# A change to a kernel

A Trainium2 kernel in raw Bass. Each change is traced through the code before it is run; then its result is given, and at the end why.

## The inputs

From the reference program:

~~~python
D_MODEL = 1024
BATCH = 1
SEQ = 512
DEPTH = 2
GRID_W = 64
CTX_LEN = 256
MLA_HEADS = 8
QK_NOPE = 64
QK_ROPE = 32
V_HEAD = 64
Q_LORA = 384
KV_LORA = 256
AXIS_ROPE = QK_ROPE // 2
ROPE_BASE = 10000.0
Q_BLOCK = 128
FNET_GROUPS = 4
FNET_GROUP_W = 64
FNET_W = FNET_GROUPS * FNET_GROUP_W
HYENA_W = 256
HYENA_CONV = 3
FILTER_EMB = 33
FILTER_ORDER = 64
DECAY_TARGET = 1e-2
FAST_DECAY_PCT = 0.3
SLOW_DECAY_PCT = 1.5
MLA_W = MLA_HEADS * V_HEAD
MIX_W = MLA_W + FNET_W + HYENA_W
OFF_Q = 0
OFF_KV = OFF_Q + Q_LORA
OFF_KR = OFF_KV + KV_LORA
OFF_F = OFF_KR + QK_ROPE
OFF_H = OFF_F + FNET_W
IN_W = OFF_H + 3 * HYENA_W
D_FF = 4 * D_MODEL
N_MOD = 6
EPS = 1e-6
N_MIXERS = 2
N_A_LAYERS = (DEPTH + 1) // 2
N_B_LAYERS = DEPTH // 2
HG_EXPAND = 128
HG_HEADS = D_MODEL // HG_EXPAND
HG_KDIM = HG_EXPAND
HG_VDIM = D_MODEL // HG_HEADS
HG_CHUNK = 32
ATT_HEAD_DIM = 128
ATT_HEADS = D_MODEL // ATT_HEAD_DIM
DILATED_GROUPS = ((128, 1), (512, 4), (2048, 16))
ROPE_THETA = 500000.0
def setup_inputs(seed=0):
    out = dict(first_inputs(seed))
    for name, value in second_inputs(seed + 1).items():
        if name != "x":
            out[name + "_2"] = value
    return out
def setup_inputs(seed=0):
    import zlib
    import numpy as np
    out = dict(_drawn_inputs(seed))
    spreads = {}
    factors = {'ctx': 3.389,
     'norm1_g': 2.864,
     'q_norm_g': 8.0,
     'kv_norm_g': 7.142,
     'hy_conv_b': 8.0,
     'hy_b1': 8.0,
     'hy_freq': 8.0,
     'hy_b2': 8.0}
    for name, (base, spread) in spreads.items():
        noise = np.random.default_rng([zlib.crc32(name.encode()), seed]).standard_normal(out[name].shape)
        drawn = base * np.exp(spread * noise) if base else spread * noise
        out[name] = jnp.asarray(drawn.astype(out[name].dtype))
    for name, factor in factors.items():
        out[name] = (out[name] * factor).astype(out[name].dtype)
    return out
~~~

## The kernel

This version passes the check below. Parts that the changes do not touch are left out, as marked.

~~~python
import itertools
import math
from contextlib import ExitStack, contextmanager
import numpy as np
import concourse.bass as bass
from concourse import mybir
F32 = mybir.dt.float32
F32R = mybir.dt.float32r
I32 = mybir.dt.int32
ALU = mybir.AluOpType
ACT = mybir.ActivationFunctionType
AX = mybir.AxisListType.X
P = 128
D = 1024
KD = D // P
LX, LC = 512, 256
T = LX + LC
X_COLS, C_COLS = (0, LX), (LX, T)
DEPTH = 2
EPS = 1e-6
HEADS, NOPE, ROPE, VDIM = 8, 64, 32, 64
# ... lines 22 to 36 left out
HALVES = ((0, LX // 2), (LX // 2, LX))
# ... lines 38 to 48 left out
    def __init__(self, nc, name, step=1):
        self.sem = nc.alloc_semaphore(name)
        self.step, self.start, self.sent = step, 0, 0
        self.turn = None
# ... lines 53 to 56 left out
    def at(self, n):
        value = (self.start + n) * self.step
        return value if self.turn is None else value + self.turn[0] * (self.turn[1] * self.step)
# ... lines 60 to 89 left out
        self.acc = signal("acc", "accumulated")
# ... lines 91 to 132 left out
        before = list(self.named)
# ... lines 134 to 142 left out
        before = {s: s.start for s in self.all()}
# ... lines 144 to 156 left out
class Split:
    def __init__(self, ctx, nc, name, shape):
        self.hi = ctx.enter_context(nc.sbuf_tensor(name + "_hi", shape, F32R))
        self.lo = ctx.enter_context(nc.sbuf_tensor(name + "_lo", shape, F32R))
        self.parts = (self.hi, self.lo)
class SplitAt:
    def __init__(self, nc, name, shape, at):
        size = 4 * shape[1] * shape[2]
        self.hi = nc.alloc_sbuf_tensor_at(name + "_hi", shape, F32R, offset=at)
        self.lo = nc.alloc_sbuf_tensor_at(name + "_lo", shape, F32R, offset=at + size)
        self.parts = (self.hi, self.lo)
class Side:
    def __init__(self, w, s, c0, n, bias):
        self.w, self.s, self.c0, self.n, self.bias = w, s, c0, n, bias
class Unit:
    def __init__(self, src, kt, n, jobs):
        self.src, self.kt, self.n, self.jobs = src, kt, n, jobs
# ... lines 174 to 180 left out
class Job:
    def __init__(self, w, a, acts, kt, m, n, engine, evac, kind="keep", hidden=None, dst=None, needs=(),
                 after=(), weights_first=True, square=None, where=None, make=None, taken=None, unit=None,
                 ready=None):
        self.where = where
        self.unit, self.ready = unit, ready or {}
        self.make, self.taken = make, taken
        self.w, self.a, self.acts, self.kt, self.m, self.n = w, a, acts, kt, m, n
# ... lines 189 to 194 stand in the diff
BEFORE = -2
def weave(main, sides):
    ahead = [[next(side, None), side] for side in sides]
    for at in itertools.chain((BEFORE,), main):
        for s in ahead:
            while s[0] is not None and s[0] <= at:
                s[0] = next(s[1], None)
    for s in ahead:
        while s[0] is not None:
            s[0] = next(s[1], None)
class Thread:
    def tensor(self, pe):
        yield from ()
    def scalar(self, act):
        yield from ()
    def vector(self, dve):
        yield from ()
# ... lines 212 to 215 left out
class Region:
    def __init__(self, S, M, slots, banks):
        self.S, self.M, self.slots, self.banks = S, M, slots, banks
        self.jobs, self.units, self.sides, self.taken = [], [], [], {}
        self.landed, self.loaded = [0] * RING, M.loaded
        M.loaded = 0
        self.held, self.slot_turn = {}, -1
        self.group_of = {}
        self.count = {"act": 0, "dve": 0}
        self.halved, self.n_wide, self.n_sums, self.last_sums = {}, 0, 0, None
        self.n_split = self.n_square = self.turn = self.norms = self.norm_batches = self.posts = self.blocks_split = 0
# ... lines 227 to 271 left out
        jobs[0].ready = needs[0]
# ... lines 273 to 278 left out
        S, M = self.S, self.M
# ... lines 280 to 287 left out
    def products(self, pe, j, k0, k1, base, share, cols=None, ready=None):
        S, M = self.S, self.M
        first = cols is None or cols[0] == 0
# ... lines 291 to 296 left out
        acc = M.ps[0:j.m, j.bank, lo:hi]
# ... lines 298 to 300 left out
        else:
            parts = [j.unit.place(t) for t in j.unit.slot]
        for k in range(k0, 0 if j.make else k1):
            for sig, n in (j.ready if ready is None else ready).get(k, ()):
                pe.wait_ge(sig.sem, sig.at(n))
# ... lines 306 to 334 left out
    def scratch(self, j):
        if j.n == LX:
            return self.M.sq[:, :, :].rearrange("p a n -> p (a n)").rearrange("p (c n) -> p c n", c=3)
        return self.M.sq[:, j.sum_nth % 2, :].rearrange("p (c n) -> p c n", c=3)
    def square_sums(self, act, j):
        S = self.S
        y, _, g, acc, fresh = j.sums
        source = self.M.ps[0:j.m, j.bank, 0:j.n] if j.engine == "act" else y
        if j.engine == "dve":
            act.wait_ge(S.by_dve.sem, S.by_dve.at(j.nth))
        if not fresh:
            both = j.n < LX and j.sum_before.n < LX
            if j.sum_nth > both:
                act.wait_ge(S["sums_added"].sem, S["sums_added"].at(j.sum_nth - both))
        dst = acc if fresh else self.scratch(j)
# ... lines 350 to 383 stand in the diff
        dve.tensor_tensor(acc[:, parts, :], acc[:, parts, :], self.scratch(j)[:, parts, :], ALU.add)\
            .then_inc(*S["sums_added"].one)
    def gpsimd(self, pool):
        S, M = self.S, self.M
        for j in self.jobs:
            if j.by_pool:
                n = j.n
                for done, added, nth, dst, i in ((S.sq_act, S.sq_add, j.square_nth, j.square[1], 0),
                                                 (S["wide_act"], S["wide_add"], j.wide_nth, j.wide[1], 1)):
# ... lines 393 to 400 stand in the diff
        landed = S.weights[u % RING]
        act.wait_ge(landed.sem, landed.at(unit.landed))
        if unit.former:
            act.wait_ge(S.acc.sem, S.acc.at(self.freed(u) + 1))
        act.activation(unit.place(unit.slot[0]), unit.place(M.ring[:, u % RING, :]), ACT.Copy).then_inc(*S.w_hi.one)
    def scalar(self, act):
        S, M = self.S, self.M
# ... lines 408 to 413 left out
        for j in self.jobs:
            m, n = j.split_nth, j.n
            if j.engine == "act" and not j.sums:
# ... lines 417 to 420 left out
                if j.kind == "relu2":
# ... lines 422 to 426 left out
                    act.activation(v2, v, ACT.Square).then_inc(*S.value.one)
                    act.wait_ge(S.value.sem, S.value.at(m + 1))
                    act.activation(j.dst(j.hidden.hi), v2, ACT.Copy).then_inc(*S.hi.one)
                else:
                    j.evac(act, acc).then_inc(*S.by_act.one)
            elif j.kind == "times":
                act.wait_ge(S.by_dve.sem, S.by_dve.at(j.nth))
                act.activation(j.dst(j.hidden.hi), M.v[:, m % 2, 0:n], ACT.Copy).then_inc(*S.hi.one)
            if j.square:
                src, dst, fresh = j.square
                act.wait_ge(S.by_dve.sem, S.by_dve.at(j.nth))
                if not fresh:
                    if j.square_nth:
                        act.wait_ge(S.sq_add.sem, S.sq_add.at(j.square_nth))
                    dst = M.sq[:, 0, 0:n]
                act.activation(dst, src, ACT.Square).then_inc(*S.sq_act.one)
            if j.wide:
                src, dst, fresh, scale = j.wide
                if not fresh:
                    if j.wide_nth:
                        act.wait_ge(S["wide_add"].sem, S["wide_add"].at(j.wide_nth))
                    dst = M.sq[:, 1, 0:n]
                act.activation(dst, src, ACT.Square, scale=scale).then_inc(*S["wide_act"].one)
# ... lines 450 to 456 left out
        S, M, unit = self.S, self.M, self.units[u]
# ... lines 458 to 460 left out
    def vector(self, dve):
        S, M = self.S, self.M
        u, halves = 1, []
# ... lines 464 to 468 left out
        for j in self.jobs:
# ... lines 470 to 474 left out
                if j.kind == "times" and m >= 2:
                    dve.wait_ge(S.lo.sem, S.lo.at(m - 1))
                j.evac(dve, M.ps[0:j.m, j.bank, 0:n]).then_inc(*S.by_dve.one)
# ... lines 478 to 484 stand in the diff
                dve.wait_ge(S.hi.sem, S.hi.at(m + 1))
                dve.tensor_tensor(j.dst(j.hidden.lo), M.v[:, m % 2, 0:n], j.dst(j.hidden.hi),
                                  ALU.subtract).then_inc(*S.lo.one)
            if j.square and not j.by_pool:
                _, dst, fresh = j.square
                dve.wait_ge(S.sq_act.sem, S.sq_act.at(j.square_nth + 1))
                if fresh:
                    dve.engine_nop().then_inc(*S.sq_add.one)
                else:
                    dve.tensor_tensor(dst, dst, M.sq[:, 0, 0:n], ALU.add).then_inc(*S.sq_add.one)
            if j.wide and not j.by_pool:
                _, dst, fresh, _ = j.wide
                dve.wait_ge(S["wide_act"].sem, S["wide_act"].at(j.wide_nth + 1))
                if fresh:
                    dve.engine_nop().then_inc(*S["wide_add"].one)
                else:
                    dve.tensor_tensor(dst, dst, M.sq[:, 1, 0:n], ALU.add).then_inc(*S["wide_add"].one)
# ... lines 502 to 505 left out
    def emit(self, nc, ahead=()):
        self.M.loaded = len(ahead)
        with self.S.stage(nc) as block:
            @block.sync
            def _(sp):
# ... lines 511 to 516 left out
            def _(pe):
                weave(self.tensor(pe), [s.tensor(pe) for s in self.sides])
            @block.scalar
            def _(act):
                weave(self.scalar(act), [s.scalar(act) for s in self.sides])
            @block.vector
            def _(dve):
                weave(self.vector(dve), [s.vector(dve) for s in self.sides])
            @block.gpsimd
            def _(pool):
                weave(self.gpsimd(pool), [s.gpsimd(pool) for s in self.sides])
class NormThread(Thread):
    SUM_BANK = 7
    def __init__(self, R, src, a, b, width, scale, bias, split, start, squares, limit, gains=0, lag=1):
        self.S, self.M, self.src, self.a, self.b, self.width = R.S, R.M, src, a, b, width
        self.scale, self.bias, self.split, self.start, self.squares = scale, bias, split, start, squares
        self.limit, self.gains, self.lag = limit, gains, lag
        self.kk = 1024 // (b - a)
        self.n_batches = KD // self.kk
        self.first, self.batch0 = R.norms, R.norm_batches
        R.norms += 1
        R.norm_batches += self.n_batches if split else 0
        R.sides.append(self)
    def needs(self):
        return {i * self.kk: [(self.S["norm_lo"], self.batch0 + i + 1)] for i in range(self.n_batches)}
    def at(self, step):
        return self.start + min(self.lag + step, self.limit)
    def batch(self, i):
        ks = slice(i * self.kk, (i + 1) * self.kk)
# ... lines 546 to 549 left out
    def tensor(self, pe):
        S, M, n = self.S, self.M, self.first
# ... lines 552 to 554 left out
        if n:
            pe.wait_ge(S["norm_ln"].sem, S["norm_ln"].at(n))
# ... lines 557 to 559 left out
        M, a, b = self.M, self.a, self.b
# ... lines 561 to 566 left out
        S = self.S
# ... lines 568 to 571 left out
    def high_parts(self, act, step, pace=0.5):
        S, a, b = self.S, self.a, self.b
        for i in range(self.n_batches):
            yield self.at(step + int(i * pace))
            ks, scr = self.batch(i)
# ... lines 577 to 585 left out
            act.activation(self.split.hi[:, ks, a:b], scr, ACT.Copy).then_inc(*S["norm_hi"].one)
    def product(self, dve, i):
        S, a, b = self.S, self.a, self.b
        ks, scr = self.batch(i)
        if self.batch0 + i >= 2:
            dve.wait_ge(S["norm_lo"].sem, S["norm_lo"].at(self.batch0 + i - 1))
        dve.tensor_tensor(scr, self.src(ks, a, b), self.spread(), ALU.mult).then_inc(*S["norm_p"].one)
    def vector(self, dve):
        S = self.S
        yield self.at(0)
        dve.wait_ge(S["norm_rstd"].sem, S["norm_rstd"].at(self.first + 1))
        yield from self.low_parts(dve, 0)
    def low_parts(self, dve, step):
        S, a, b = self.S, self.a, self.b
        self.product(dve, 0)
        self.product(dve, 1)
        for i in range(self.n_batches):
            yield self.at(step + 1 + i // 2)
            ks, scr = self.batch(i)
# ... lines 605 to 617 left out
class EntryNormThread(NormThread):
    FIRST_BANK = 6
    def __init__(self, R, sides, residual_at, *args):
        self.sides, self.wides, self.residual_at = sides, R.n_wide, residual_at
        super().__init__(R, *args)
    def turn(self):
        return self.at(0) + (0.3 if self.limit == 0 else 0)
    def tensor(self, pe):
        S, M, n, a, b = self.S, self.M, self.first, self.a, self.b
        half = a // (b - a)
        yield self.turn()
        for sig, value in ((S.sq_add, self.squares), (S["wide_add"], self.wides), (S["eps_ones"], 1)):
            pe.wait_ge(sig.sem, sig.at(value))
        pe.wait_ge(S["norm_ln"].sem, S["norm_ln"].at(n))
# ... lines 632 to 639 left out
    def scalar(self, act):
        S, M, a, b = self.S, self.M, self.a, self.b
        n, half = self.first, a // (b - a)
        rs, first = M.rs[:, a:b], M.wide[:, a:b]
# ... lines 644 to 646 left out
        act.activation(rs, M.ps[:, self.SUM_BANK, a:b], ACT.Ln, scale=1.0 / self.width, bias=M.eps_squared[:, 0:1])\
            .then_inc(*S["norm_ln"].one)
# ... lines 649 to 651 left out
        act.wait_ge(S["norm_ln"].sem, S["norm_ln"].at(n + 1))
        act.activation(rs, rs, ACT.Exp, scale=-0.5).then_inc(*S["norm_rstd"].one)
        act.wait_ge(S["entry_ln"].sem, S["entry_ln"].at(half + 1))
        act.activation(first, first, ACT.Exp, scale=-0.5).then_inc(*S["entry_rstd"].one)
        act.wait_ge(S["entry_gain"].sem, S["entry_gain"].at(1))
        yield from self.high_parts(act, 0)
    def vector(self, dve):
        S, M, a, b = self.S, self.M, self.a, self.b
        yield from super().vector(dve)
        yield self.at(8) + 1
        half = a // (b - a)
        dve.wait_ge(S["entry_rstd"].sem, S["entry_rstd"].at(half + 1))
        total, first = M.total[:, a:b], M.wide[:, a:b]
        chain(dve, S.dve, dve.scalar_tensor_tensor(total, M.ps[:, self.SUM_BANK, a:b], D * EPS * EPS, first, ALU.add,
                                                   ALU.mult))
        chain(dve, S.dve, dve.tensor_tensor(total, total, first, ALU.mult))
        dve.tensor_scalar(total, total, -D * EPS, None, ALU.add).then_inc(*S["entry_total"].one)
        for k in range(KD):
            if k % 4 == 0:
                yield self.start + self.residual_at + k // 4
            x = M.x[:, k, a:b]
# ... lines 673 to 681 stand in the diff
    def spread(self):
# ... lines 683 to 701 stand in the diff
        yield self.at(1)
        act.preload_act_table_set("natural_log_exp_and_others")
        self.rstd(act, self.SUM_BANK, S["norm_sum"], S["norm_ln"], S["norm_rstd"], self.first)
        if self.last:
            return
        act.wait_ge(S["post_mean"].sem, S["post_mean"].at(n + 1))
        act.activation(t, t, ACT.Ln, scale=1.0 / self.width, bias=M.eps[:, 0:1]).then_inc(*S["post_ln"].one)
        act.wait_ge(S["post_ln"].sem, S["post_ln"].at(n + 1))
        act.activation(t, t, ACT.Exp, scale=-0.5).then_inc(*S["post_rstd"].one)
        yield from self.high_parts(act, 2, 1)
    def mean(self, dve):
# ... lines 713 to 719 stand in the diff
        chain(dve, S.dve, dve.tensor_tensor(t, square, root, ALU.mult))
        chain(dve, S.dve, dve.scalar_tensor_tensor(t, cross, 2.0, t, ALU.mult, ALU.add))
        chain(dve, S.dve, dve.tensor_tensor(t, t, root, ALU.mult))
        chain(dve, S.dve, dve.tensor_tensor(total, total, t, ALU.add))
        dve.tensor_scalar(t, total, 0.0, None, ALU.max).then_inc(*S["post_mean"].one)
    def residual(self, dve, i):
        S, M, n, a, b = self.S, self.M, self.post, self.a, self.b
        ks, scr = self.batch(i)
        root = M.rs[:, a:b].unsqueeze(1).to_broadcast([P, self.kk, b - a])
        if self.batch0:
            dve.wait_ge(S["norm_lo"].sem, S["norm_lo"].at(self.batch0 - (i == 0)))
        chain(dve, S["post_p"], dve.tensor_tensor(scr, self.y(ks, a, b), root, ALU.mult))
        x = self.src(ks, a, b)
        dve.tensor_tensor(x, x, scr, ALU.add).then_inc(*S["post_x"].one)
    def product(self, dve, i):
        S = self.S
        dve.wait_ge(S["post_x"].sem, S["post_x"].at(2 * self.post + i + 1))
# ... lines 737 to 742 stand in the diff
            for i in range(2):
                self.residual(dve, i)
            return
# ... lines 746 to 752 left out
        for i in range(self.n_batches):
            yield self.at(3 + i)
            ks, scr = self.batch(i)
            dve.wait_ge(S["norm_hi"].sem, S["norm_hi"].at(self.batch0 + i + 1))
            dve.tensor_tensor(self.split.lo[:, ks, self.a:self.b], scr, self.split.hi[:, ks, self.a:self.b],
                              ALU.subtract).then_inc(*S["norm_lo"].one)
class LeaveThread(Thread):
    def __init__(self, R, B, dst, border, half, start):
        self.R, self.S, self.M, self.tok, self.dst, self.border, self.start = R, R.S, R.M, B.tokens, dst, border, start
        self.half = half
        self.items = [(2 * half + t, kh) for kh in range(2) for t in range(2)]
        self.banks = (0, 1, 2, 3) if half else (6,) * 4
        self.former = [R.taken[b] for b in self.banks] if half else []
        self.n0 = 4 * half
        R.sides.append(self)
    def kept(self, eng, n):
        by_dve = n // 4 + (n % 4 == 3)
        for name, count in (("left_by_dve", by_dve), ("left_by_act", n - by_dve)):
            if count:
                eng.wait_ge(self.S[name].sem, self.S[name].at(count))
    def tensor(self, pe):
        S, M = self.S, self.M
        for i, ((t, kh), bank) in enumerate(zip(self.items, self.banks)):
            yield self.start + 0.5 * i
            if i in (0, 2):
                pe.wait_ge(S["post_x"].sem, S["post_x"].at(2 * self.border.post + 1 + i // 2))
# ... lines 779 to 786 left out
        S, M = self.S, self.M
# ... lines 788 to 799 left out
    def sync(self, sp):
        S = self.S
        for i, (t, kh) in enumerate(self.items):
# ... lines 803 to 805 left out
            sp.dma_start(self.dst[t][:, c], self.tok[:, t, c]).then_inc(*S.out.one)
        if self.half:
            sp.wait_ge(S.out.sem, S.out.at(8))
class SplitThread(Thread):
    def __init__(self, R, blocks, split, lo, hi, start, made=()):
        self.made = made
        self.S, self.blocks, self.split, self.lo, self.hi, self.start = R.S, blocks, split, lo, hi, start
        self.first = R.blocks_split
        R.blocks_split += len(blocks)
        R.sides.append(self)
    def needs(self):
        return {k: [(self.S["block_lo"], self.first + n + 1)] for n, (k, _) in enumerate(self.blocks)}
    def scalar(self, act):
        yield self.start
        for sig, n in self.made:
            act.wait_ge(sig.sem, sig.at(n))
        for k, block in self.blocks:
            act.activation(self.split.hi[:, k, self.lo:self.hi], block, ACT.Copy).then_inc(*self.S["block_hi"].one)
    def vector(self, dve):
        S = self.S
        yield self.start
        for n, (k, block) in enumerate(self.blocks):
            dve.wait_ge(S["block_hi"].sem, S["block_hi"].at(self.first + n + 1))
            dve.tensor_tensor(self.split.lo[:, k, self.lo:self.hi], block, self.split.hi[:, k, self.lo:self.hi],
                              ALU.subtract).then_inc(*S["block_lo"].one)
class SideThread(Thread):
    TURN_BANKS = (6, 5)
    WIDE = 512
    def __init__(self, R, plan, sw, sa, start, pitch, gains, lag=2, free=()):
        self.S, self.M, self.plan, self.sw, self.sa = R.S, R.M, plan, sw, sa
        self.gains, self.lag, self.free = gains, lag, free
        self.times, self.done = [start], [0]
        for side, _ in plan:
            self.times.append(self.times[-1] + pitch[side.n - 1])
            self.done.append(self.done[-1] + (KD - 1) * side.n)
        self.quiet = []
        R.sides += [self, SideStore(self)]
    def at(self, u, k):
        at = self.times[u] + (self.times[u + 1] - self.times[u]) * k / KD
        for a, b in self.quiet:
            at += b - a if at > a else 0
        return at
# ... lines 848 to 851 left out
    def sync(self, sp):
        S, n = self.S, 4 * len(self.plan)
        for i in range(n):
# ... lines 855 to 857 left out
            if i == 0:
                for sig, value in self.free:
                    sp.wait_ge(sig.sem, sig.at(value))
# ... lines 861 to 867 left out
    def tensor(self, pe):
        S, M = self.S, self.M
        for u, (side, _) in enumerate(self.plan):
# ... lines 871 to 874 left out
            for c in range(side.n):
                sums = self.column(u, c)
# ... lines 877 to 882 left out
        S, M = self.S, self.M
        for u, (side, _) in enumerate(self.plan):
# ... lines 885 to 905 left out
    def __init__(self, side):
        self.side = side
    def vector(self, dve):
        S, M, sides = self.side.S, self.side.M, self.side
# ... lines 910 to 927 left out
def feature_jobs(acts, kt, blocks, groups, engine, evac, m=P, k0=0, **more):
    jobs = [
        Job(lambda w, k, c=c: w[:, k, c:c + m], lambda part, k, g=g: part[:, k0 + k, g[0]:g[1]], acts, kt, m,
            g[1] - g[0], engine(b) if callable(engine) else engine,
            evac and (lambda e, acc, b=b, g=g: evac(e, acc, b, g)),
            dst=lambda t, b=b, g=g: t[:, b, g[0]:g[1]], where=(b, g), **more)
# ... lines 934 to 936 left out
def norm(nc, S, M, src, kt, width, groups, out, scale, bias=None, split=None, k0=0, add=None, summed=None):
# ... lines 938 to 940 left out
    with S.stage(nc) as block:
        @block.scalar
        def _(act):
# ... lines 944 to 955 left out
            for k in range(kt if add is None else 0):
# ... lines 957 to 959 left out
                for a, b in groups:
                    dst = M.f[:, k % 2, a - lo:b - lo] if split else out(k, a, b)
# ... lines 962 to 968 left out
        def _(dve):
# ... lines 970 to 991 left out
        def _(pe):
# ... lines 993 to 1006 left out
def load(nc, S, pairs):
    with S.stage(nc) as block:
        @block.sync
        def _(sp):
# ... lines 1011 to 1020 left out
def px_cut(io, l, c0, jobs=()):
# ... lines 1022 to 1026 left out
    for _ in range(n):
# ... lines 1028 to 1039 left out
        jobs = []
# ... lines 1041 to 1047 left out
def braid(threads):
    ahead = [[next(t, None), t] for t in threads]
    while True:
# ... lines 1051 to 1053 left out
        first = min(live, key=lambda a: a[0])
        first[0] = next(first[1], None)
def run_braided(nc, S, threads):
    with S.stage(nc, own=True) as block:
        @block.sync
        def _(sp):
            braid([t.sync(sp) for t in threads])
        @block.tensor
        def _(pe):
            braid([t.tensor(pe) for t in threads])
        @block.scalar
        def _(act):
            braid([t.scalar(act) for t in threads])
        @block.vector
        def _(dve):
            braid([t.vector(dve) for t in threads])
        @block.gpsimd
        def _(pool):
            braid([t.gpsimd(pool) for t in threads])
class BankOwners:
    def __init__(self, M):
        self.M, self.owner, self.taken = M, {}, []
    def claim(self, pe, bank, *freed):
        for sig, n in self.owner.pop(bank, ()):
# ... lines 1078 to 1084 left out
        self.nc, self.S, self.M, self.io, self.l = nc, S, M, io, l
        self.banks = BankOwners(M)
        self.last = l == DEPTH - 1
# ... lines 1088 to 1114 left out
    def __init__(self, R, M, io, last_reader=None):
        self.S, self.M, self.io, self.last_reader = R.S, M, io, last_reader
        R.sides.append(self)
    def sync(self, sp):
        S, M = self.S, self.M
# ... lines 1120 to 1125 left out
class FourierThread(Thread):
    def __init__(self, X, sb, lo, length, banks, t_in, t_ch, t_tok, before=None):
        self.X, self.lo, self.length, self.nt, self.banks = X, lo, length, length // P, banks
        self.t_in, self.t_ch, self.t_tok, self.before = t_in, t_ch, t_tok, before
        self.half = length // 2
# ... lines 1131 to 1135 left out
        at = (np_ + 1) * wide
# ... lines 1137 to 1142 left out
        X, S = self.X, self.X.S
# ... lines 1144 to 1147 left out
    def parts(self, t):
        return (0, 1) if t < self.nt // 2 else ((0, 2) if t == self.nt // 2 else (1, 2))
    def tensor(self, pe):
        X, S, M, nt = self.X, self.X.S, self.X.M, self.nt
# ... lines 1152 to 1181 left out
        S, M, n, h = self.X.S, self.X.M, self.length, self.half
# ... lines 1183 to 1208 left out
    def __init__(self, X, t_kv, t_q):
        self.X, self.t_kv, self.t_q = X, t_kv, t_q
        groups = [X_COLS] if X.last else [X_COLS, C_COLS]
        M = X.M
        self.parts = [(3, 2, KV_LORA, [X_COLS, C_COLS], lambda i: M.f[:, i, :], (4, 5), M.rs[:, :], "kv_norm_g"),
                      (0, 3, Q_LORA, groups, lambda i: X.q_squares[:, i, :], (6, 7), M.sq[:, 0, :], "q_norm_g")]
    def scalar(self, act):
        X, S, M = self.X, self.X.S, self.X.M
        yield 0.1
        for k0, n, _, groups, squares, _, _, _ in self.parts:
# ... lines 1219 to 1223 left out
        for part, (_, _, width, groups, _, banks, rs, _) in enumerate(self.parts):
# ... lines 1225 to 1228 left out
        for part, (_, _, _, groups, _, _, rs, _) in enumerate(self.parts):
# ... lines 1230 to 1233 left out
        X, S, M = self.X, self.X.S, self.X.M
        done = 0
        for part, (_, n, _, groups, squares, banks, _, _) in enumerate(self.parts):
# ... lines 1237 to 1247 left out
        X, S, M = self.X, self.X.S, self.X.M
        for part, (k0, n, _, groups, _, _, rs, gain) in enumerate(self.parts):
# ... lines 1250 to 1258 left out
    def __init__(self, X, t_in, start):
        self.X, self.t_in, self.start = X, t_in, start
    def sync(self, sp):
        X, S = self.X, self.X.S
# ... lines 1263 to 1269 left out
        X, S, M = self.X, self.X.S, self.X.M
# ... lines 1271 to 1282 left out
        X, S, M = self.X, self.X.S, self.X.M
# ... lines 1284 to 1289 left out
    def __init__(self, X, t_in, start):
        self.X, self.t_in, self.start = X, t_in, start
    def sync(self, sp):
        X, S = self.X, self.X.S
# ... lines 1294 to 1300 left out
        X, S, M = self.X, self.X.S, self.X.M
# ... lines 1302 to 1308 left out
        X, S, M = self.X, self.X.S, self.X.M
# ... lines 1310 to 1323 left out
    def __init__(self, X, start):
        self.X, self.start = X, start
    def gpsimd(self, pool):
        X, S = self.X, self.X.S
# ... lines 1328 to 1334 left out
    def __init__(self, X, head, start, banks):
        self.X, self.head, self.start, self.banks = X, head, start, banks
        self.keys = head % 2 == 0
        kept, accs = ((5, 1) if X.last else (6, 2)), ((3, 1) if X.last else (3, 2))
        before = lambda n: head // 2 * sum(n) + head % 2 * n[0]
        self.kept, self.n_kept = before(kept), kept[head % 2]
        self.accs = before(accs)
        X.heads.append(self)
    def needs(self):
        S, h = self.X.S, self.head
# ... lines 1345 to 1351 left out
        X, M, h = self.X, self.X.M, self.head
# ... lines 1353 to 1357 left out
        X, S, M, h = self.X, self.X.S, self.X.M, self.head
# ... lines 1359 to 1381 left out
        X, S, M, h = self.X, self.X.S, self.X.M, self.head
# ... lines 1383 to 1385 left out
        scale = 1.0 / math.sqrt(QK)
# ... lines 1387 to 1404 left out
        X, S, M, h = self.X, self.X.S, self.X.M, self.head
        bank, q = self.banks[0], X.q[h % 2]
        scale = 1.0 / math.sqrt(QK)
# ... lines 1408 to 1423 left out
    def __init__(self, X, t_in):
        self.X, self.t_in = X, t_in
    def sync(self, sp):
        X, S = self.X, self.X.S
# ... lines 1428 to 1432 left out
        X, S = self.X, self.X.S
# ... lines 1434 to 1437 left out
        halves = lambda c0: w[:, :, c0:c0 + ROPE].rearrange("p m (a b) -> p m a b", a=2)
        for half in range(2):
# ... lines 1440 to 1444 left out
    def __init__(self, X, start, width):
        self.X, self.start, self.width = X, start, width
        self.units = []
        for h in range(HEADS):
            self.units += [(h, i * 2 * P, 0, T) for i in range(2)] + ([] if X.last else [(h, LX, LX, LC)])
        self.n_items, self.y_bank = 2 * len(self.units), []
        self.t_ps = X.flat[:, self.T_BANK * 512:self.T_BANK * 512 + T]
    def at(self, n, inside):
        return self.start + n * self.width / 2 + inside
# ... lines 1454 to 1456 left out
        at = n % 2 * 1024
        return self.X.flat[:, at:at + self.wide(n)]
    def scores(self, pe, n):
        X, S = self.X, self.X.S
# ... lines 1461 to 1584 left out
    def __init__(self, X, sb, lo, length, t_in, t_conv, t_z, t_f, t_b, before=None):
        self.X, self.lo, self.length, self.nt, self.before = X, lo, length, length // P, before
        self.t_in, self.t_conv, self.t_z, self.t_f, self.t_b = t_in, t_conv, t_z, t_f, t_b
        self.half = length // 2
        self.ta = sb("mx_ta", [P, self.nt // 2, 2, length], 44)
        self.ti = sb("mx_ti", [P, self.nt, 2, self.half], 52)
        self.uv = sb("mx_uv", [P, 2, length], 64)
        self.zt = sb("mx_zt", [P, self.nt, HY], 60)
        self.yf = sb("mx_yf", [P, self.nt, 2, HY], 64)
        self.kf = sb("mx_kf", [P, self.nt, 2, HY], 72)
        self.z0 = before.z0 + 2 if before else 0
        self.f0 = before.f0 + before.nt if before else 0
        self.fills = {}
# ... lines 1598 to 1723 left out
    def __init__(self, X, units, start, after=None):
        self.X, self.units, self.start, self.after = X, units, start, after
# ... lines 1726 to 1793 left out
    def at(self, name, shape, n, dtype=F32):
        return self.nc.alloc_sbuf_tensor_at(name, shape, dtype, offset=self.kb(n))
SIDES_IN, SIDES_LATE = range(4, 10), range(10, 12)
SIDE_PITCH = 5.4, 5.2
def first_layer(nc, S, M, io, l, B=None):
# ... lines 1799 to 1849 left out
    with ExitStack() as ctx:
        if last:
            h, hid, slots = B.h, B.hid1, B.slots
        else:
            h = Split(ctx, nc, f"h_mix{l}", [P, KD, hi])
            hid = SplitAt(nc, f"hid{l}", [P, KD, hi], M.slab)
            scr = ctx.enter_context(nc.sbuf_tensor(f"scr{l}", [P, 2, 1024], F32))
# ... lines 1857 to 1864 left out
        else:
            sw = ctx.enter_context(nc.sbuf_tensor("side_w0", [P, 2, 2, wide], F32))
            more = ctx.enter_context(nc.sbuf_tensor("side_a0", [P, 2, wide], F32))
# ... lines 1868 to 1957 left out
    def __init__(self, R, B, io, start, free):
        self.S, self.M, self.B, self.io, self.start, self.free = R.S, R.M, B, io, start, free
        R.sides.append(self)
# ... lines 1961 to 2002 left out
    def __init__(self, R, B, n, jobs, mix, tail):
        self.R, self.S, self.M, self.B, self.n, self.jobs, self.mix, self.tail = R, R.S, R.M, B, n, jobs, mix, tail
        self.former = [R.taken[b] for b in range(3, BANKS) if n == 0 and b in R.taken]
        self.norms = R.norms
        R.sides.append(self)
# ... lines 2008 to 2196 left out
    def __init__(self, nc, M, at):
        names = ("sg", "kk", "b", "eb", "nb", "ke", "qs", "gs")
        made = [nc.alloc_sbuf_tensor_at("r_" + n, [P, LX], F32, offset=at + 2048 * i) for i, n in enumerate(names)]
        self.sg, self.kk, self.b, self.eb, self.nb, self.ke, self.qs, self.gs = (m[:, :] for m in made)
        self.st = nc.alloc_sbuf_tensor_at("r_st", [P, LX // CHUNK, P], F32, offset=at + 2048 * len(names))
        f, sq = (t[:, :, :].rearrange("p a b -> p (a b)") for t in (M.f, M.sq))
        self.sqs, self.rn, self.vf = (f[:, i * LX:(i + 1) * LX] for i in range(3))
        self.at, self.ket, self.v = (sq[:, i * LX:(i + 1) * LX] for i in range(3))
# ... lines 2205 to 2238 left out
class DilatedThread(Thread):
    STEPS, ITEMS = 6, 4
    def __init__(self, R, B, n, ends, k_jobs, following):
        self.R, self.S, self.M, self.B, self.n, self.ends, self.k_jobs = R, R.S, R.M, B, n, ends, k_jobs
        self.following = following
        self.s_ps = R.M.ps[:, 3:5, :].rearrange("p a b -> p (a b)")[:, 0:T]
        self.t_ps = R.M.ps[:, 5:7, :].rearrange("p a b -> p (a b)")[:, 0:T]
        self.y_ps = R.M.ps[:, 7, :]
        self.former = [R.taken[b] for b in range(3, BANKS) if n == 0 and b in R.taken]
        R.sides.append(self)
    def at(self, u, inside=0):
        ends = self.following if self.following else [self.ends[-1]] * self.STEPS
        return ends[u] + (0 if self.following else inside)
# ... lines 2252 to 2262 left out
    def tensor(self, pe):
# ... lines 2264 to 2266 left out
        for u in range(self.STEPS):
            yield self.at(u, 0.18 * u)
            if u >= 2:
# ... lines 2270 to 2273 left out
                tiles = [(v[:, 0, j, :], j) for j in range(4)] + [(v[:, g, i, :], 3 + g) for g in (1, 2)]
# ... lines 2275 to 2313 left out
    def vector(self, dve):
        S, M, n, base, masks = self.S, self.M, self.n, self.n * self.ITEMS, self.B.masks
        for u in range(self.STEPS):
# ... lines 2317 to 2329 left out
            if u == self.STEPS - 1:
                dve.wait_ge(S.mixed.sem, S.mixed.at(n + 1))
                dst = M.y[:, n, :].rearrange("p (m r) -> p r m", r=4)
                dve.tensor_copy(dst, self.y_ps.rearrange("p (r m) -> p r m", r=4)).then_inc(*S.stored.one)
# ... lines 2334 to 2341 left out
    def __init__(self, attended):
        self.attended = attended
# ... lines 2344 to 2348 left out
    def __init__(self, attended, third_slot_read):
        self.attended, self.third_slot_read = attended, third_slot_read
# ... lines 2351 to 2377 left out
class TableThread(Thread):
    def __init__(self, R, dst, src, start):
        self.R, self.dst, self.src, self.start, self.batches = R, dst, src, start, R.norm_batches
        R.sides.append(self)
    def sync(self, sp):
# ... lines 2383 to 2385 left out
        sp.dma_start(self.dst, self.src).then_inc(*S.landed.one)
class DilatedBuffers:
    def __init__(self, nc, at, v_at, mask_at, rot_at):
        def sb(name, shape, offset):
            return nc.alloc_sbuf_tensor_at("d_" + name, shape, F32, offset=offset)
        size = 2 * GROUPS2 * LX * 4
        self.qk = [sb(f"qk{b}", [P, 2 * GROUPS2, LX], at + b * size) for b in range(2)]
        self.vf = sb("vf", [P, 2, LX], at + 2 * size)
        self.swp = sb("swp", [ROT, 2, LX], at + 2 * size + 4096)
        self.v = [sb(f"v{b}", [P, GROUPS2, 4, P], v_at + b * 6144) for b in range(2)]
        self.masks = sb("masks", [P, 4 * LX + 2 * P], mask_at)
        self.rot = [sb(f"rot{i}", [ROT, LX], rot_at + 2048 * i) for i in range(2)]
def dilated(R, io, h, B, normed):
# ... lines 2399 to 2452 left out
    last = []
    for n, (ends, k_jobs) in enumerate(heads):
        following = heads[n + 1][0] if n + 1 < H2 else None
        if not following:
            last.append(SplitThread(R, [(b, M.y[:, b, :]) for b in range(KD - 1)], h, 0, LX, ends[-1],
# ... lines 2458 to 2462 left out
    last.append(SplitThread(R, [(KD - 1, M.y[:, KD - 1, :])], h, 0, LX, ends[-1], [(S.stored, H2)]))
    return {**last[0].needs(), **last[1].needs()}
FFN_PARTS = ((0, 3), (3, 4), (7, 4))
N_LATE = 3
def second_network(nc, S, M, io, R, B, entered):
    gx = [X_COLS]
    h, hid, mix, slots = B.h, B.hid, B.mix, B.slots
    def summed(js, gain):
# ... lines 2471 to 2477 stand in the diff
        return e.tensor_copy(M.y[:, b, g[0]:g[1]], acc)
    def add_y(e, acc, b, g):
        y = M.y[:, b, g[0]:g[1]]
        return e.tensor_tensor(y, y, acc, ALU.add)
    def out_jobs(unit, c, g, split, kt, evac, gain):
# ... lines 2483 to 2489 stand in the diff
            at = R.add(*out_jobs(units[c], c, half, split, kt, evac, gain))
        return at
    def output(l, units, split, ready, banks):
        gain = 4 * l + 1
        group = out_jobs(units[0], 0, X_COLS, split, KD, None, gain) + out_jobs(units[1], 1, HALVES[0], split, KD,
                                                                               None, gain)
# ... lines 2496 to 2510 left out
        first = border(HALVES[0], at, gain + 1, mod)
# ... lines 2512 to 2587 left out
    dst = io["out"][0].rearrange("(t p) d -> t p d", p=P)
# ... lines 2589 to 2599 left out
class Memory:
# ... lines 2601 to 2626 left out
    def fresh(self):
# ... lines 2628 to 2634 left out
class VectorThread(Thread):
# ... lines 2636 to 2666 left out
    def sync(self, sp):
        yield -6
        sp.dma_start(self.X.M.ident[:, :], self.X.io["ident"]).then_inc(*self.X.S.landing("identity_landed").one)
# ... lines 2670 to 2688 left out
def gain_products(dve, M, s, norms=(0, 1)):
    def gain(dst, m, side, g):
# ... lines 2691 to 2701 left out
class ModulationThread(Thread):
    SLOTS = 3
    WIDE = 512
    SUM_BANK, TURN_BANK = 0, 1
    def __init__(self, X, rows, start, pitch, n):
        self.X, self.rows, self.start, self.pitch, self.n = X, rows, start, pitch, n
    def at(self, u):
        return self.start + u * self.pitch
# ... lines 2710 to 2777 left out
    def __init__(self, X, start):
        self.X, self.start = X, start
# ... lines 2780 to 2798 left out
    def __init__(self, X, lb, start):
        self.X, self.lb, self.start = X, lb, start
# ... lines 2801 to 2818 left out
class EnterThread(Thread):
    BANKS = (2, 3)
    def __init__(self, X, start, pitch):
        self.X, self.start, self.pitch = X, start, pitch
        M = X.M
        self.tok = [t[:, :, :].rearrange("p a n -> p (a n)")[:, 0:D] for t in (M.f, M.sq)]
# ... lines 2825 to 2847 left out
    def square(self, t):
# ... lines 2849 to 2871 left out
    def __init__(self, nc, ctx, S, io, length):
        nt = length // P
        self.length, self.nt, self.io, self.S = length, nt, io, S
        sb = lambda name, shape: ctx.enter_context(nc.sbuf_tensor(f"{name}{length}", shape, F32))
        self.emb, self.decay = sb("emb", [EMB, length]), sb("decay", [P, nt, 2 * HY])
        self.tk = sb("tk", [P, nt, 2, length // 2])
        self.emb_landed, self.landed = S.landing(f"filter_emb_{length}"), S.landing(f"filter_tables_{length}")
# ... lines 2879 to 3015 left out
    def __init__(self, S, M, io):
        self.S, self.M, self.io, self.banks = S, M, io, BankOwners(M)
class StoredThread(Thread):
    def __init__(self, X, at, n):
        self.X, self.at, self.n = X, at, n
# ... lines 3021 to 3148 left out
~~~

## The check

Each version is built for the chip and then run in the instruction-level simulator with its race detector on. The run must end, and the outputs must be finite and agree with the reference within bounds. A version can fail by a data race, a semaphore race, a deadlock, NaN or inf, wrong values, a read of memory that it has not written, or a refusal by the build. The simulator fills memory that was never written with NaN and refuses most reads of bytes that still belong to an earlier tile.

## Change 1, to the kernel above

~~~diff
--- before.py
+++ after.py
@@ -189,6 +189,7 @@
         self.engine, self.evac, self.kind, self.hidden, self.dst = engine, evac, kind, hidden, dst
         self.needs, self.after, self.weights_first = needs, after, weights_first
         self.square, self.wide, self.sums, self.by_pool, self.slow = square, None, None, False, False
+        self.closes = False
 def cut(w, r0, r1, c0, n=UNIT, jobs=()):
     src = w[r0:r1, bass.ds(c0, n)].rearrange("(k p) n -> p k n", p=P)
     return Unit(src, (r1 - r0) // P, n, list(jobs))
@@ -350,34 +351,23 @@
         if j.engine == "act":
             act.wait_ge(S.acc.sem, S.acc.at(j.at + 1))
             act.activation(y, source, ACT.Identity, scale=g, bias=0.0).then_inc(*S["sums_act"].one)
-            act.activation(dst[:, 2, :], source, ACT.Square, scale=g)
+            weighted = act.activation(dst[:, 2, :], source, ACT.Square, scale=g)
+            if fresh:
+                weighted.then_inc(*S["sums_added"].one)
             act.activation(dst[:, 0, :], source, ACT.Square).then_inc(*S.by_act.one)
             return
-        act.activation(dst[:, 0, :], source, ACT.Square)
+        plain = act.activation(dst[:, 0, :], source, ACT.Square)
+        if fresh:
+            plain.then_inc(*S["sums_added"].one)
         if not j.sums_last:
             act.activation(dst[:, 2, :], source, ACT.Square, scale=g)
         act.activation(y, source, ACT.Identity, scale=g, bias=0.0).then_inc(*S["sums_act"].one)
-    def add_sums(self, pool, j):
-        S = self.S
-        y, x, _, acc, fresh = j.sums
-        for sig, n in j.sums_after:
-            pool.wait_ge(sig.sem, sig.at(n))
-        pool.wait_ge(S["sums_act"].sem, S["sums_act"].at(j.sum_nth + 1))
-        if fresh:
-            pool.tensor_tensor(acc[:, 1, :], y, x, ALU.mult).then_inc(*S["sums_added"].one)
-            return
-        if not j.sums_last:
-            pool.tensor_tensor(self.scratch(j)[:, 1, :], y, x, ALU.mult).then_inc(*S["sums_product"].one)
     def added_by_dve(self, j):
         return j.sums and not j.sums[4]
     def add_half(self, dve, j):
         S, acc = self.S, j.sums[3]
-        parts = slice(0, 1 if j.sums_last else 3)
-        if j.sums_last:
-            dve.wait_ge(S["sums_act"].sem, S["sums_act"].at(j.sum_nth + 1))
-        else:
-            products = sum(1 for o in self.jobs[:j.at + 1] if o.sums and not o.sums[4] and not o.sums_last)
-            dve.wait_ge(S["sums_product"].sem, S["sums_product"].at(products))
+        parts = slice(0, 1) if j.sums_last else slice(0, 3, 2)
+        dve.wait_ge(S["sums_act"].sem, S["sums_act"].at(j.sum_nth + 1))
         if j.engine == "act":
             self.wait_done(dve, j)
         dve.wait_ge(S["sums_added"].sem, S["sums_added"].at(j.sum_nth))
@@ -393,8 +383,6 @@
                     pool.wait_ge(done.sem, done.at(nth + 1))
                     pool.wait_ge(added.sem, added.at(nth))
                     pool.tensor_tensor(dst, dst, M.sq[:, i, 0:n], ALU.add).then_inc(*added.one)
-            if j.sums:
-                self.add_sums(pool, j)
         yield 0
     def high(self, act, u):
         S, M, unit = self.S, self.M, self.units[u]
@@ -478,7 +466,7 @@
             for other in halves:
                 self.add_half(dve, other)
             halves = [j] if self.added_by_dve(j) else []
-            if halves and not (j.at + 1 < len(self.jobs) and self.jobs[j.at + 1].sums):
+            if halves and (j.closes or not (j.at + 1 < len(self.jobs) and self.jobs[j.at + 1].sums)):
                 self.add_half(dve, j)
                 halves = []
             if j.kind != "keep":
@@ -673,9 +661,9 @@
             o = dve.scalar_tensor_tensor(x, x, M.col("final_norm_g", k=k), M.wide[:, a:b], ALU.mult, ALU.mult)
         o.then_inc(*S["entered"].one)
 class BorderThread(NormThread):
-    SECOND_BANK = 6
-    def __init__(self, R, y, last, *args):
-        self.y, self.last, self.sums = y, last, R.n_sums
+    CROSS_BANK = 6
+    def __init__(self, R, tiles, y, last, *args):
+        self.tiles, self.y, self.last, self.sums = tiles, y, last, R.n_sums
         self.post = R.posts
         R.posts += 1
         super().__init__(R, *args)
@@ -683,19 +671,47 @@
         return self.M.rs[:, LX:T].unsqueeze(1).to_broadcast([P, self.kk, self.b - self.a])
     def tensor(self, pe):
         S, M, n, a, b = self.S, self.M, self.post, self.a, self.b
+        if not self.last:
+            yield from self.cross_products(pe)
         yield self.start + 1.3
         pe.wait_ge(S["sums_added"].sem, S["sums_added"].at(self.sums))
         pe.wait_ge(S["norm_ln"].sem, S["norm_ln"].at(self.first))
+        if n:
+            pe.wait_ge(S["post_mean"].sem, S["post_mean"].at(n - n % 2 if self.last else n))
         pe.matmul(M.ps[:, self.SUM_BANK, 0:b - a], M.ones[:, :], M.sums[:, 0, a:b], start=True, stop=True)\
             .then_inc(*S["norm_sum"].one)
         if self.last:
             return
-        if n:
-            pe.wait_ge(S["post_mean"].sem, S["post_mean"].at(n))
-        for i in (1, 2):
-            mm = pe.matmul(M.ps[:, self.SECOND_BANK, (i - 1) * (b - a):i * (b - a)], M.ones[:, :], M.sums[:, i, a:b],
-                           start=True, stop=True)
-        mm.then_inc(*S["post_sum"].one)
+        yield self.start + 1.75
+        pe.wait_ge(S["norm_ln"].sem, S["norm_ln"].at(self.first + 1))
+        pe.matmul(M.ps[:, self.SUM_BANK, b - a:2 * (b - a)], M.ones[:, :], M.sums[:, 2, a:b], start=True, stop=True)
+        pe.wait_ge(S["cross_kept"].sem, S["cross_kept"].at(n + 1))
+        pe.matmul(M.ps[:, self.SUM_BANK, 0:b - a], M.ones[:, :], M.sums[:, 1, a:b], start=True, stop=True)\
+            .then_inc(*S["post_sum"].one)
+    def cross_products(self, pe):
+        S, M, n, a, b = self.S, self.M, self.post, self.a, self.b
+        for i, j in enumerate(self.tiles):
+            yield j.at + 0.8
+            if i == 0:
+                for sig, count in j.sums_after:
+                    pe.wait_ge(sig.sem, sig.at(count))
+                if n:
+                    pe.wait_ge(S["cross_kept"].sem, S["cross_kept"].at(n - n % 2))
+            if a and j.n < LX:
+                pe.wait_ge(S["cross_kept"].sem, S["cross_kept"].at(n))
+            pe.wait_ge(S["sums_act"].sem, S["sums_act"].at(j.sum_nth + 1))
+            k = j.where[0]
+            for c in range(a, b, P):
+                mm = pe.matmul(M.ps[:, self.CROSS_BANK, c:c + P], M.x[:, k, c:c + P], M.y[:, k, c:c + P],
+                               start=i == 0 and c == 0, stop=i == len(self.tiles) - 1, skip_group_check=True)
+        mm.then_inc(*S["cross_sum"].one)
+    def keep_cross(self, dve):
+        S, M, n, a, b = self.S, self.M, self.post, self.a, self.b
+        dve.wait_ge(S["cross_sum"].sem, S["cross_sum"].at(n + 1))
+        diagonal = M.ident[:, :].unsqueeze(1).to_broadcast([P, (b - a) // P, P])
+        dve.tensor_tensor(M.sums[:, 1, a:b].rearrange("p (i c) -> p i c", c=P),
+                          M.ps[:, self.CROSS_BANK, a:b].rearrange("p (i c) -> p i c", c=P), diagonal, ALU.mult)\
+            .then_inc(*S["cross_kept"].one)
     def scalar(self, act):
         S, M, n = self.S, self.M, self.post
         t = M.rs[:, LX:T]
@@ -713,7 +729,7 @@
         S, M, n, a, b = self.S, self.M, self.post, self.a, self.b
         w = b - a
         t, total, root = M.rs[:, LX:T], M.total[:, a:b], M.rs[:, a:b]
-        cross, square = (M.ps[:, self.SECOND_BANK, i * w:(i + 1) * w] for i in range(2))
+        cross, square = (M.ps[:, self.SUM_BANK, i * w:(i + 1) * w] for i in range(2))
         dve.wait_ge(S["post_sum"].sem, S["post_sum"].at(n + 1))
         if n:
             dve.wait_ge(S["norm_p"].sem, S["norm_p"].at(self.batch0))
@@ -737,6 +753,9 @@
         super().product(dve, i)
     def vector(self, dve):
         S, n = self.S, self.post
+        if not self.last:
+            yield self.at(0)
+            self.keep_cross(dve)
         yield self.at(1)
         dve.wait_ge(S["norm_rstd"].sem, S["norm_rstd"].at(self.first + 1))
         if self.last:
@@ -2471,7 +2490,7 @@
         for j in js:
             b, (a, e) = j.where
             j.sums = (M.y[:, b, a:e], M.x[:, b, a:e], M.gain2[:, gain, b:b + 1], M.sums[:, :, a:e], b == 0)
-            j.sums_last, j.slow = gain == 7, a > 0
+            j.sums_last, j.slow, j.gain_row = gain == 7, a > 0, gain
             j.sums_after = [(S["entered"], 2)] if gain == 1 else [(S["post_x"], gain - 1)]
         return js
     def keep_y(e, acc, b, g):
@@ -2483,7 +2502,9 @@
         engine = "act" if evac is None else "dve"
         return on(unit, summed(feature_jobs(split, kt, [(2 * c, 0), (2 * c + 1, P)], [g], engine, evac), gain))
     def border(half, at, scale=None, bias=None, limit=2 * N_LATE):
-        return BorderThread(R, lambda ks, a, b: M.y[:, ks, a:b], scale is None, lambda ks, a, b: M.x[:, ks, a:b], *half, D,
+        R.jobs[at].closes = True
+        tiles = [j for j in R.jobs if j.sums and j.gain_row == R.jobs[at].gain_row and j.where[1][0] <= half[0] < j.where[1][1]]
+        return BorderThread(R, tiles, lambda ks, a, b: M.y[:, ks, a:b], scale is None, lambda ks, a, b: M.x[:, ks, a:b], *half, D,
                             scale and (lambda k, a: M.gain2[:, scale, k:k + 1]), bias, scale and h, at, 0, limit, 0, 0)
     def late(units, split, kt, evac, half, gain):
         for c in range(4 - N_LATE, 4):
~~~

### Trace

1. The diff, hunk by hunk.
   - `Job.__init__`: adds `closes`.
   - `square_sums`: on a fresh tile, ACT itself increments `sums_added`. `add_sums` (Pool, `sums_product`) is deleted. `add_half` uses `slice(0, 3, 2)` and waits on `sums_act`.
   - `gpsimd`: the call to `add_sums` goes.
   - `vector`: an early `add_half` when `j.closes`.
   - `BorderThread`: takes `tiles`; `CROSS_BANK` is 6; PE matmuls of `M.x` against `M.y`; `keep_cross` on DVE writes `M.sums[:, 1]`; new semaphores `cross_sum` and `cross_kept`; the two other sums go into `SUM_BANK` 7.
   - `mean`: reads bank 7.
   - `vector` of the border: calls `keep_cross`.
   - `summed`, `border`: set `gain_row` and `closes`, and select `tiles`.

2. Arithmetic. `pe.matmul(... M.x[:, k, c:c + P], M.y[:, k, c:c + P])` gives, per the Trainium skill's TensorE page, lhsT.T @ rhs. That is a 128x128 token-by-token product over 128 features, accumulated over the tiles. Its diagonal is the sum of x*y per token. `keep_cross` multiplies by the identity, and the `ones` matmul adds over partitions, which leaves that diagonal broadcast to all partitions. This equals the old product summed by `ones`. In `mean`, `cross` is columns 0:w (from `sums[:, 1]`) and `square` is w:2w (from `sums[:, 2]`), matching the two new matmuls.

3. Written-bits of bank 6. Does the second half ever start its group? With a=256, `c == 0` never holds, so it has no start. The first half's i=0, c=0 matmul has start, and the PSUM page says that clears the bits of the whole 2 KiB bank. Then c=128 finds clear bits and overwrites. The second half's c=256 and 384 on its first tile also overwrite. The order of the two threads matters: tile 0 is the X_COLS tile in both lists, both yield `j.at + 0.8`, and `weave` runs sides in list order. Border 0 is created first (`first = border(HALVES[0], ...)`), so start comes first. For n=2, start waits `cross_kept` at 2; for n=3, at 3-1=2. Both halves of the previous pair are therefore read before the clear.

4. Collisions on bank 6. DVE reads 0:256 in `keep_cross` for n=0 while PE might write 256:512 of the same bank, which the PSUM page calls an error. Second-half narrow tiles wait `cross_kept` at n=1. The wide tiles were issued earlier on PE, where matmuls complete in program order, so `cross_sum` from half 0 covers them. Closed.

5. Other users of bank 6. EntryNorm's first bank is finished before `entered`, which tile 0 awaits at 2 for gain 1. The dilated `t_ps` covers banks 5 and 6. Its results reach `stored`, then the split, then the output products, before any output tile has `sums_act`. LeaveThread's bank 6 follows the last border, which has no cross product. Which banks the ordinary jobs take is in omitted lines. The old border wrote bank 6 with only a `post_mean` wait, so jobs around it had to avoid it; the new writes start several jobs earlier, at the wide tile, and the printed lines do not settle that window.

6. Reads of x and y. PE waits `sums_act` at `sum_nth + 1`, which follows the in-place or PSUM-sourced Identity that writes y. For x at gain 3 the wait is only `post_x` at 2, while each border makes two increments. Is half 1's x unordered for the wide tile? The products of that stage wait on `norm_lo` on this same PE queue, and DVE issues that low part after `product` has awaited `post_x`. The order holds through PE's own earlier waits. In the other direction, `residual` writes x after `keep_cross` awaited `cross_sum` on DVE, so PE has finished reading.

7. `sums_added`. Formerly Pool incremented on fresh tiles. With an ACT-evacuated fresh tile, the weighted square increments before the plain square finishes. `add_half` for tile 1 waits `sums_act` at 2 and `wait_done` for its own ACT job, which is later on the FIFO ACT queue, so `acc[:, 0]` is complete. With a DVE-evacuated tile, the plain square increments first, and the next tile's `sums_act` is behind the weighted one. Values: fresh takes 0 to 1, tile 1 waits 1 and gives 2, tile 7 of a half waits its own `sum_nth`. Can a fresh ACT increment of the next gain overtake DVE's last addition? ACT reaches that job only through `by_dve` or `acc`, both downstream of the border's PE wait `sums_added` at `self.sums`. No race.

8. `add_half` operands. `slice(0, 3, 2)` takes parts 0 and 2 of acc and scratch, exactly what ACT writes; part 1 of scratch is no longer written or read. In the last stage only part 0 is used. No unwritten bytes are read. `sums[:, 1]` is now written only by `keep_cross`, and PE reads it after `cross_kept` at n+1.

9. Bank 7. Norm sum goes to 0:w; ACT's Ln reads it; the next write waits `norm_ln` at first+1. Then the square goes to w:2w, the cross sum to 0:w, each with start and nothing left to accumulate. DVE reads after `post_sum`, whose increment rides on the later matmul. The next border's first write waits `post_mean` at n. The last borders n=6 and 7 wait 6 and 7-1=6; six non-last borders produce six. Entry reads of bank 7 end before `entered`. The dilated `y_ps` follows products that need border 3's `norm_lo`, hence after its mean.

10. Deadlock. DVE at job `at` runs its evacuation if the job is DVE's, adds the pending half, and with `closes` adds its own half; the additions need ACT's `sums_act`, for an ACT job also its `by_act`, and the earlier `sums_added`. Without `closes`, the last half's addition would follow `keep_cross`. `keep_cross` needs PE's cross at `at + 0.8`, which needs `sums_act` of the same tile and, in a second half, also `cross_kept` of the border before. ACT's squares need `sums_added` of earlier tiles, already issued on DVE. PE's 0.8 must lie after job j's own products. The main yields are omitted, but EntryNorm's turn at start+0.3 for `limit == 0` awaits squares counted by its caller, which suggests that an index is yielded once its job is issued. The step at +1.75 sits in the same unit interval as the old +1.3. No cycle appears.

11. Legality. `keep_cross` has one PSUM input and the identity from SBUF, both starting at partition 0, and writes SBUF. Cross outputs are 128 columns in one bank. `mean` keeps one PSUM tensor input per instruction. `M.ident` was loaded in a much earlier stage. `M.x` and `M.y` element types are in omitted lines; `Memory` is not printed, but both are used as plain tensors throughout and split elsewhere into F32R parts. The added names go through `S[...]`, as `sums_product` did. `R.jobs[at]` is a sums job if `R.add` returns the last index, which `start = at` already presumes.

12. Weighing. No printed line yields a certain fault. The riskiest new access is PE's earlier writing of bank 6 across the two halves; it is closed by `start=i == 0 and c == 0`, the `cross_kept` waits and the sides' order, with job banks as the residual doubt, a possible PSUM race, followed by a PE-order stall. The forecast is a pass.

Verdict before the run: it passes the check (chance of passing: 77 in 100).

### Result

The version passed the check. It also gave the right result on a Trainium2 chip.

## Why change 1 passed

A near version failed with a data race:

~~~text
PsumBankConflict: PSUM bank conflict (core 0): Activation READ(ps) and the earlier PE WRITE(ps) both use PSUM bank 7, partitions 0-31, and nothing orders them: the earlier instruction is PE instruction #9672 and engine Activation is only synchronized with PE instructions through #9671.
Prior Instruction I-17195 :  PE Matmult out=[dt.float32@ps_set+3840:[[4096, 128], [1, 256]]] in=[dt.float32@sums_10995_set+1024:[[1536, 128], [1, 256]], dt.float32@ones_set:[[128, 128], [1, 128]]] start_tensor_calc=True stop_tensor_calc=True tile_size=(128, 128) tile_position=(0, 0) 
[cut]
~~~

From that version to this one:

~~~diff
--- before.py
+++ after.py
@@ -678,12 +678,12 @@
         pe.wait_ge(S["norm_ln"].sem, S["norm_ln"].at(self.first))
         if n:
-            pe.wait_ge(S["post_mean"].sem, S["post_mean"].at(n))
+            pe.wait_ge(S["post_mean"].sem, S["post_mean"].at(n - n % 2 if self.last else n))
         pe.matmul(M.ps[:, self.SUM_BANK, 0:b - a], M.ones[:, :], M.sums[:, 0, a:b], start=True, stop=True)\
             .then_inc(*S["norm_sum"].one)
         if self.last:
             return
-        pe.matmul(M.ps[:, self.SUM_BANK, b - a:2 * (b - a)], M.ones[:, :], M.sums[:, 2, a:b], start=True, stop=True)
         yield self.start + 1.75
         pe.wait_ge(S["norm_ln"].sem, S["norm_ln"].at(self.first + 1))
+        pe.matmul(M.ps[:, self.SUM_BANK, b - a:2 * (b - a)], M.ones[:, :], M.sums[:, 2, a:b], start=True, stop=True)
         pe.wait_ge(S["cross_kept"].sem, S["cross_kept"].at(n + 1))
         pe.matmul(M.ps[:, self.SUM_BANK, 0:b - a], M.ones[:, :], M.sums[:, 1, a:b], start=True, stop=True)\
@@ -698,4 +698,6 @@
                 if n:
                     pe.wait_ge(S["cross_kept"].sem, S["cross_kept"].at(n - n % 2))
+            if a and j.n < LX:
+                pe.wait_ge(S["cross_kept"].sem, S["cross_kept"].at(n))
             pe.wait_ge(S["sums_act"].sem, S["sums_act"].at(j.sum_nth + 1))
             k = j.where[0]
~~~

The place most easily broken is bank 7, which now holds both the norm sum and the two later sums. ACT's `rstd` reads it after `norm_sum`, so a further PE write must wait until that read ends. The line is `pe.wait_ge(S["norm_ln"].sem, S["norm_ln"].at(self.first + 1))`, standing before both later matmuls.

The near version issued the `M.sums[:, 2, a:b]` matmul before that wait. Its message names it: output 3840 = 7·512 + 256, bank 7 from column 256; input offset 1024 = 2·512, part 2 with a = 0. ACT was synchronized only through #9671, likely the matmul carrying `norm_sum`; #9672 followed. Disjoint columns do not help. The deciding rule is in the message and the Trainium skill's PSUM page: two engines may not use one bank and quadrant at once. The page says the chip raises an error; the near version on a chip is not run.

The same hunk sets `n - n % 2 if self.last else n`. Borders 6 and 7 both wait for 6; a wait for 7 would likely never be met, since the printed `vector` path of a last border returns after its two `residual` calls, and the printed increment of `post_mean` is DVE's, in `mean`. That hang is not run.

The trace in hindsight. The forecast was right. Step 9 decided it: it follows bank 7 from the norm sum through ACT's Ln to "the next write waits `norm_ln` at first+1", the very order the near version lacked, and recounts 7-1=6 for the last border. 

Step 12 ranked bank 6 as the riskiest access, while the near run broke in bank 7. Steps 3 and 5 rested partly on omitted lines: the creation of the later borders and the ordinary jobs' banks. Step 10 inferred the main yields from EntryNorm. The pass settles, for the simulator, the job-bank doubt and the feared stall; the separate chip run gave the right result.

To carry over. When sums that had two PSUM banks are packed into one, check that each later PE write waits for the other engine's read of the earlier sum, even where the columns differ.
